# A change to a kernel

A Trainium2 kernel in Tile. Each change is traced through the code before it is run; then its result is given, and at the end why.

## The inputs

From the reference program:

~~~python
D_MODEL = 2048
BATCH = 1
SEQ = 256
DEPTH = 2
PLE_DIM = 256
N_EVEN = (DEPTH + 1) // 2
N_ODD = DEPTH // 2
CHUNK = 64
CONV_W = 4
EPS = 1e-6
A_DK = 128
A_WIDTH = D_MODEL // 2
A_HEADS = A_WIDTH // A_DK
A_DV = A_WIDTH // A_HEADS
A_QK = A_HEADS * A_DK
B_WIDTH = D_MODEL // 2
B_BLOCK = 128
B_BLOCKS = B_WIDTH // B_BLOCK
LRU_C = 8.0
C_DK = 128
C_DV = 256
C_WIDTH = D_MODEL
C_HEADS = C_WIDTH // C_DV
C_QK = C_HEADS * C_DK
EVEN_IN = 2 * A_QK + 2 * A_WIDTH + 2 * B_WIDTH
EVEN_MIX = A_WIDTH + B_WIDTH
ODD_IN = 2 * C_QK + 3 * C_WIDTH + 2 * C_HEADS
ODD_MIX = C_WIDTH
kernel_name = "hybrid_hgrn2_rglru_mlstm_trunk"
_drawn_inputs = setup_inputs
def setup_inputs(seed: int = 0) -> dict:
    key = jax.random.key(seed)
    ks = jax.random.split(key, 32)
    def nrm(k, shape, scale):
        return jax.random.normal(k, shape, jnp.float32) * scale
    u = jax.random.uniform(ks[12], (N_EVEN, B_WIDTH), jnp.float32, minval=0.9, maxval=0.999)
    a0 = u ** (1.0 / LRU_C)
    return {
        "x": nrm(ks[0], (BATCH, SEQ, D_MODEL), 1.0),
        "p": nrm(ks[1], (DEPTH, BATCH, SEQ, PLE_DIM), 1.0),
        "e_norm": 1.0 + nrm(ks[2], (N_EVEN, D_MODEL), 0.02),
        "e_w_in": nrm(ks[3], (N_EVEN, D_MODEL, EVEN_IN), D_MODEL ** -0.5),
        "a_lb_logits": nrm(ks[4], (N_EVEN + 1, A_QK), 0.1),
        "a_norm": 1.0 + nrm(ks[5], (N_EVEN, A_WIDTH), 0.02),
        "b_conv_w": nrm(ks[6], (N_EVEN, CONV_W, B_WIDTH), CONV_W ** -0.5),
        "b_conv_b": nrm(ks[7], (N_EVEN, B_WIDTH), 0.01),
        "b_w_r": nrm(ks[8], (N_EVEN, B_BLOCKS, B_BLOCK, B_BLOCK), B_BLOCK ** -0.5),
        "b_b_r": nrm(ks[9], (N_EVEN, B_WIDTH), 0.1),
        "b_w_i": nrm(ks[10], (N_EVEN, B_BLOCKS, B_BLOCK, B_BLOCK), B_BLOCK ** -0.5),
        "b_b_i": nrm(ks[11], (N_EVEN, B_WIDTH), 0.1),
        "b_lambda": jnp.log(a0) - jnp.log1p(-a0),
        "e_w_out": nrm(ks[13], (N_EVEN, EVEN_MIX, D_MODEL), EVEN_MIX ** -0.5),
        "o_norm": 1.0 + nrm(ks[14], (N_ODD, D_MODEL), 0.02),
        "o_w_in": nrm(ks[15], (N_ODD, D_MODEL, ODD_IN), D_MODEL ** -0.5),
        "c_conv_w": nrm(ks[16], (N_ODD, CONV_W, 2 * C_QK), CONV_W ** -0.5),
        "c_conv_b": nrm(ks[17], (N_ODD, 2 * C_QK), 0.01),
        "c_b_i": nrm(ks[18], (N_ODD, C_HEADS), 0.1),
        "c_b_f": jnp.linspace(3.0, 6.0, C_HEADS, dtype=jnp.float32)[None, :] + nrm(ks[19], (N_ODD, C_HEADS), 0.1),
        "c_norm": 1.0 + nrm(ks[20], (N_ODD, C_WIDTH), 0.02),
        "o_w_out": nrm(ks[21], (N_ODD, ODD_MIX, D_MODEL), ODD_MIX ** -0.5),
        "ple_w": nrm(ks[22], (DEPTH, PLE_DIM, D_MODEL), PLE_DIM ** -0.5),
        "ple_norm": 1.0 + nrm(ks[23], (DEPTH, D_MODEL), 0.02),
        "ple_gate_w": nrm(ks[24], (DEPTH, D_MODEL, D_MODEL), D_MODEL ** -0.5),
        "final_norm": 1.0 + nrm(ks[25], (D_MODEL,), 0.02),
    }
def setup_inputs(seed=0):
    import zlib
    import numpy as np
    out = dict(_drawn_inputs(seed))
    spreads = {}
    factors = {'e_norm': 4.76,
     'a_lb_logits': 8.0,
     'a_norm': 7.628,
     'b_conv_b': 4.057,
     'b_b_r': 8.0,
     'b_b_i': 8.0,
     'o_norm': 5.758,
     'c_conv_b': 200.0,
     'c_b_i': 64.0,
     'c_norm': 31.492,
     'ple_norm': 32.938,
     'final_norm': 20.155}
    for name, (base, spread) in spreads.items():
        noise = np.random.default_rng([zlib.crc32(name.encode()), seed]).standard_normal(out[name].shape)
        drawn = base * np.exp(spread * noise) if base else spread * noise
        out[name] = __import__('jax').numpy.asarray(drawn.astype(out[name].dtype))
    for name, factor in factors.items():
        out[name] = (out[name] * factor).astype(out[name].dtype)
    return out
~~~

## The kernel

This version passes the check below.

~~~python
from contextlib import ExitStack
import numpy as np
import concourse.bacc as bacc
import concourse.bass as bass
import concourse.tile as tile
from concourse import mybir
from concourse.bass_utils import run_bass_kernel_spmd
from concourse._compat import with_exitstack
F32 = mybir.dt.float32
F32R = mybir.dt.float32r
I32 = mybir.dt.int32
U32 = mybir.dt.uint32
AF = mybir.ActivationFunctionType
ALU = mybir.AluOpType
PSUM = bass.MemoryType.PSUM
P = 128
T = 256
D = 2048
KT = D // P
EPS = 1e-6
RSQRT_MAGIC = 0x5F3759DF
_PRM = [
    ("en", 16), ("on", 16), ("fn", 16), ("pn0", 16), ("pn1", 16),
    ("lg0", 8), ("lg1", 8), ("an", 8), ("bcw", 32), ("bcb", 8),
    ("bbr", 8), ("bbi", 8), ("lam", 8), ("ccw", 64), ("ccb", 16),
    ("cn", 16), ("cbi", 1), ("cbf", 1),
]
PRM = {}
_o = 0
for _n, _w in _PRM:
    PRM[_n] = (_o, _w)
    _o += _w
NPRM = _o
LEVELS = [1, 2, 4, 8, 16, 32, 64]
MASKED = [b for b in LEVELS if b < 32]
NCST = 128 + 64 * len(MASKED) + 256 + 64
@with_exitstack
def trunk(ctx: ExitStack, tc: tile.TileContext, a, out):
    nc = tc.nc
    v, s, gp, te, sy = nc.vector, nc.scalar, nc.gpsimd, nc.tensor, nc.sync
    cp = ctx.enter_context(tc.tile_pool(name="cp", bufs=1))
    wp = ctx.enter_context(tc.tile_pool(name="wp", bufs=4))
    ap = ctx.enter_context(tc.tile_pool(name="ap", bufs=12))
    hp = ctx.enter_context(tc.tile_pool(name="hp", bufs=4))
    tp = ctx.enter_context(tc.tile_pool(name="tp", bufs=2))
    pm = ctx.enter_context(tc.tile_pool(name="pm", bufs=3, space=PSUM))
    px = ctx.enter_context(tc.tile_pool(name="px", bufs=3, space=PSUM))
    pst = ctx.enter_context(tc.tile_pool(name="pst", bufs=2, space=PSUM))
    lanes = {}
    def start(lane, gen):
        lanes.setdefault(lane, []).append(gen)
    def step(lane):
        q = lanes.get(lane)
        while q:
            if next(q[0], lanes) is not lanes:
                return True
            q.pop(0)
        return False
    last = {}
    def pump():
        with ExitStack() as behind:
            for ins in [last[x] for x in ['act', 'dve'] if x in last]:
                behind.enter_context(tc.issue_after(ins))
            for lane in list(lanes):
                step(lane)
    def drain(*which):
        for lane in which:
            while step(lane):
                pass
    prm = cp.tile([P, NPRM], F32, name="prm")
    cst = cp.tile([P, NCST], F32, name="cst")
    ones = cp.tile([P, T], F32, name="ones")
    gp.memset(ones, 1.0)
    ident = cst[:, 0:128]
    c0 = 128
    lmask = {}
    for b in MASKED:
        lmask[b] = cst[:, c0:c0 + 64].bitcast(U32)
        c0 += 64
    tri2 = cst[:, c0:c0 + 256]
    c0 += 256
    sel8 = cst[:, c0:c0 + 64].rearrange("p (h m) -> p h m", m=8)
    def pc(name, i=0, n=None):
        o, w = PRM[name]
        return prm[:, o + i:o + i + (n or 1)]
    def pall(name):
        return pc(name, 0, PRM[name][1])
    def load_weights(src):
        parts = []
        for hf in range(2):
            raw = wp.tile([P, 1024], F32, name="raw", tag="raw", bufs=5)
            sy.dma_start(out=raw, in_=src[:, hf * 1024:(hf + 1) * 1024])
            hi = wp.tile([P, 1024], F32R, name="whi", tag="whi")
            lo = wp.tile([P, 1024], F32R, name="wlo", tag="wlo")
            with tc.high_priority(offset=400):
                last["act"] = s.copy(hi, raw).ins
                last["dve"] = v.tensor_tensor(out=lo, in0=raw, in1=hi.bitcast(F32), op=ALU.subtract).ins
            parts.append((hi, lo))
        return parts
    def split_act(src, name):
        hi = ap.tile([P, 512], F32R, name="ahi", tag="ahi")
        lo = ap.tile([P, 512], F32R, name="alo", tag="alo")
        s.copy(hi, src)
        v.tensor_tensor(out=lo, in0=src, in1=hi.bitcast(F32), op=ALU.subtract)
        return hi, lo
    def mm3(o, whi, wlo, xhi, xlo, first, end):
        te.matmul(o, whi, xhi, start=first, stop=False)
        te.matmul(o, whi, xlo, start=False, stop=False)
        last["pe"] = te.matmul(o, wlo, xhi, start=False, stop=end).ins
    def project(w, pair, act, which=(0, 1)):
        ps = pm.tile([P, 512], F32, name="mm", tag="mm")
        for j in which:
            parts = load_weights(w[2 * pair + j])
            for k in range(KT):
                hi, lo = parts[k // 8]
                c = (k % 8) * P
                ah, al = act[k // 2]
                t = (k % 2) * T
                mm3(ps[:, j * T:(j + 1) * T], hi[:, c:c + P], lo[:, c:c + P],
                    ah[:, t:t + T], al[:, t:t + T], k == 0, k == KT - 1)
                if k == 7:
                    pump()
        return ps
    def project_tok(w, j, act):
        ps = [pm.tile([P, 512], F32, name="mm", tag="mm") for _ in range(2)]
        for kq in range(4):
            parts = load_weights(w[4 * j + kq])
            for hf in range(2):
                for kk in range(4):
                    k = kq * 4 + kk
                    hi, lo = parts[kk // 2]
                    c = (kk % 2) * 512
                    ah, al = act[k // 2]
                    t = (k % 2) * T + hf * P
                    xh, xl = ah[:, t:t + P], al[:, t:t + P]
                    wh, wl = hi[:, c:c + 512], lo[:, c:c + 512]
                    te.matmul(ps[hf], xh, wh, start=(k == 0), stop=False)
                    te.matmul(ps[hf], xh, wl, start=False, stop=False)
                    last["pe"] = te.matmul(ps[hf], xl, wh, start=False, stop=(k == KT - 1)).ins
                if hf == 0:
                    pump()
        return ps
    def rsqrt(y):
        n = y.shape[0]
        t, r, yh = (tp.tile([8, T], F32, name=x, tag=x, bufs=1)[0:n, :] for x in ("rst", "rsr", "rsy"))
        newton(y, t, r, yh)
        return r
    def newton(y, t, r, yh):
        v.tensor_scalar(t.bitcast(I32), y.bitcast(I32), 1, None, op0=ALU.logical_shift_right)
        v.tensor_scalar(r.bitcast(I32), t.bitcast(I32), -1, RSQRT_MAGIC, op0=ALU.mult, op1=ALU.add)
        v.tensor_scalar(yh, y, -0.5, None, op0=ALU.mult)
        for _ in range(3):
            v.tensor_tensor(out=t, in0=r, in1=r, op=ALU.mult)
            v.tensor_tensor(out=t, in0=t, in1=yh, op=ALU.mult)
            v.scalar_tensor_tensor(r, t, 1.5, r, op0=ALU.add, op1=ALU.mult)
    def rsqrt_cols(y):
        t, r, yh = (tp.tile([P, 2], F32, name=n, tag=n) for n in ("rct", "rcr", "rcy"))
        newton(y, t, r, yh)
        return r
    def rs_tok(accs, final=False):
        st = [pst.tile([P, 512], F32, name="st", tag="st") for _ in range(2)]
        for i, x in enumerate(accs):
            for hf in range(2):
                te.matmul(st[hf][:, 0:1], x[:, hf * P:(hf + 1) * P], ones[:, 0:1],
                          start=(i == 0), stop=(i == len(accs) - 1))
        y = tp.tile([P, 2], F32, name="rsv2", tag="rsv2")
        for hf in range(2):
            v.tensor_scalar(y[:, hf:hf + 1], st[hf][:, 0:1], 1.0 / D, EPS, op0=ALU.mult, op1=ALU.add)
        if not final:
            return rsqrt_cols(y)
        r, t = (tp.tile([P, 2], F32, name=n, tag=n) for n in ("rcr", "rct"))
        s.activation(r, y, AF.Sqrt)
        v.reciprocal(r, r)
        v.tensor_tensor(out=t, in0=r, in1=r, op=ALU.mult)
        v.tensor_tensor(out=t, in0=t, in1=y, op=ALU.mult)
        v.tensor_scalar(t, t, -0.5, 1.5, op0=ALU.mult, op1=ALU.add)
        v.tensor_tensor(out=r, in0=t, in1=r, op=ALU.mult)
        return r
    def to_free(rt):
        dg = tp.tile([P, T], F32, name="dg", tag="dg", bufs=1)
        v.tensor_tensor(out=dg.rearrange("p (h t) -> p h t", h=2), in0=ident.unsqueeze(1).to_broadcast([P, 2, P]),
                        in1=rt.unsqueeze(2).to_broadcast([P, 2, P]), op=ALU.mult)
        st = pst.tile([P, 512], F32, name="st", tag="st")
        te.matmul(st[:, 0:T], ones[:, 0:P], dg, start=True, stop=True)
        return st[:, 0:T]
    def split8(x, name):
        n = x.shape[0]
        hi = tp.tile([8, T], F32R, name=name + "h", tag="s8h", bufs=1)[0:n, :]
        lo = tp.tile([8, T], F32R, name=name + "l", tag="s8l", bufs=1)[0:n, :]
        v.tensor_copy(hi, x)
        v.tensor_tensor(out=lo, in0=x, in1=hi.bitcast(F32), op=ALU.subtract)
        return hi, lo
    def spread(o, parts, h):
        n = parts[0].shape[0]
        w = identr[0:n, h:h + 1].to_broadcast([n, P])
        te.matmul(o, w, parts[0], start=True, stop=False)
        te.matmul(o, w, parts[1], start=False, stop=True)
    def halves(acc):
        return [acc[:, 0:T], acc[:, T:2 * T]]
    def free_copy(rt, name):
        ps = to_free(rt)
        rs = tp.tile([P, T], F32, name=name, tag="rsb")
        s.copy(rs, ps)
        return rs
    def add_square(eng, acc, src, first):
        if first:
            s.activation(acc, src, AF.Square)
        else:
            sq = tp.tile([P, 512], F32, name="sq", tag="sq")
            s.activation(sq, src, AF.Square)
            eng.tensor_tensor(out=acc, in0=acc, in1=sq, op=ALU.add)
    def normed(hq, rs, g, act):
        for j in range(8):
            n = tp.tile([P, 512], F32, name="hn", tag="hn")
            for i in range(2):
                k = 2 * j + i
                v.scalar_tensor_tensor(n[:, i * T:(i + 1) * T], hq[k // 4][:, (k % 4) * T:(k % 4 + 1) * T],
                                       pc(g, k), rs, op0=ALU.mult, op1=ALU.mult)
            act.append(split_act(n, "n"))
            if j % 2:
                yield
    def gained(src, g, j):
        n = tp.tile([P, 512], F32, name="hn", tag="hn")
        for i in range(2):
            k = 2 * j + i
            v.tensor_scalar(n[:, i * T:(i + 1) * T], src[:, i * T:(i + 1) * T], pc(g, k), None, op0=ALU.mult)
        return split_act(n, "g")
    def gate_split(w, pair, src, single):
        hi = ap.tile([P, 512], F32R, name="ahi", tag="ahi")
        lo = ap.tile([P, 512], F32R, name="alo", tag="alo")
        for c, n, ps in blocks(w, pair, act, single):
            th = tp.tile([P, 512], F32, name="th", tag="th")[:, 0:n]
            s.activation(th, ps, AF.Tanh, scale=0.5)
            v.scalar_tensor_tensor(th, th, 1.0, ps, op0=ALU.add, op1=ALU.mult)
            v.tensor_tensor(out=th, in0=th, in1=src()[:, c:c + n], op=ALU.mult)
            s.copy(hi[:, c:c + n], th)
            v.tensor_tensor(out=lo[:, c:c + n], in0=th, in1=hi[:, c:c + n].bitcast(F32), op=ALU.subtract)
        return hi, lo
    def pair_of(hq, j):
        return hq[j // 2][:, (j % 2) * 512:(j % 2 + 1) * 512]
    def load_p(i):
        praw = tp.tile([P, 512], F32, name="praw", tag="hn")
        sy.dma_start(out=praw, in_=a["pT"][i])
        return split_act(praw, "p")
    def ple(i, pact, pool, tag, between=None):
        ah, al = pact
        pls = []
        for b in range(2):
            parts = load_weights(a["pw"][2 * i + b])
            if b == 1 and between is not None:
                between()
            for j in range(4):
                ps = pm.tile([P, 512], F32, name="mm", tag="mm")
                hi, lo = parts[j // 2]
                for jj in range(2):
                    for k in range(2):
                        c = ((j % 2) * 4 + jj * 2 + k) * P
                        mm3(ps[:, jj * T:(jj + 1) * T], hi[:, c:c + P], lo[:, c:c + P],
                            ah[:, k * T:(k + 1) * T], al[:, k * T:(k + 1) * T], k == 0, k == 1)
                pl = pool.tile([P, 512], F32, name="pl", tag=tag, bufs=10 if tag == "qk" else 8)
                if j % 2:
                    v.tensor_copy(pl, ps)
                else:
                    s.copy(pl, ps)
                pls.append(pl)
        return pls
    def ple_norm(i, pls):
        acc = cp.tile([P, 512], F32, name="placc", tag="placc")
        for j, pl in enumerate(pls):
            add_square(gp, acc, pl, j == 0)
            if j % 4 == 3:
                yield
        for j, pl in enumerate(pls):
            for jj in range(2):
                o = pl[:, jj * T:(jj + 1) * T]
                v.tensor_scalar(o, o, pgh[i][:, 2 * j + jj:2 * j + jj + 1], None, op0=ALU.mult)
        yield
        rt = rs_tok(halves(acc))
        yield
        rs = free_copy(rt, "plrs")
        yield
        for j, pl in enumerate(pls):
            x3 = pl.rearrange("p (j t) -> p j t", j=2)
            gp.tensor_tensor(out=x3, in0=x3, in1=rs.unsqueeze(1).to_broadcast([P, 2, T]), op=ALU.mult)
            if j % 2:
                yield
    def finish_layer(hq, w_out, w_gate, y, pls, acc, g):
        act = []
        for j in range(8):
            for c, w, ps in blocks(w_out, j, y, j == 7):
                hh = pair_of(hq, j)[:, c:c + w]
                v.tensor_tensor(out=hh, in0=ps, in1=hh, op=ALU.add)
            act.append(split_act(pair_of(hq, j), "h"))
        drain("pl")
        nxt = []
        sqs = []
        warm = tp.tile([P, 1], F32, name="warm", tag="warm", bufs=1)
        for j in range(8):
            hh = pair_of(hq, j)
            for c, w, ps in blocks(w_gate, j, act, j == 7):
                th = tp.tile([P, 512], F32, name="th", tag="th")[:, 0:w]
                s.activation(th, ps, AF.Tanh, scale=0.5)
                v.scalar_tensor_tensor(th, th, 1.0, pls[j][:, c:c + w], op0=ALU.add, op1=ALU.mult)
                hc = hh[:, c:c + w]
                v.tensor_tensor(out=hc, in0=hc, in1=th, op=ALU.add)
                if j == 7:
                    sq = tp.tile([P, 512], F32, name="sq", tag="sq")[:, 0:w]
                    if g is None and c:
                        s.activation(warm, th[:, 0:1], AF.Sqrt, scale=0.0)
                    s.activation(sq, hc, AF.Square)
                    sqs.append(sq)
                if g is None:
                    k = 2 * j + c // T
                    for i in range(w // T):
                        o = hc[:, i * T:(i + 1) * T]
                        if j < 7:
                            continue
                        v.tensor_scalar(o, o, pc("fn", k + i), None, op0=ALU.mult)
            if j < 7:
                add_square(gp, acc, hh, j == 0)
            if g is not None:
                nxt.append(gained(hh, g, j))
            elif j < 7:
                for i in range(2):
                    o = hh[:, i * T:(i + 1) * T]
                    v.tensor_scalar(o, o, pc("fn", 2 * j + i), None, op0=ALU.mult)
        return nxt, halves(acc) + sqs
    def blocks(w, j, act, single):
        if not single:
            yield 0, 512, project(w, j, act)
        else:
            for c in range(2):
                yield c * T, T, project(w, j, act, (c,))[:, c * T:(c + 1) * T]
    def small(n, name, rows=P):
        return cp.tile([rows, n], F32, name=name)
    xq = []
    def load_x():
        sy.dma_start(out=prm, in_=a["prm"])
        for i in range(4):
            t = hp.tile([P, 1024], F32, name="hq", tag="h")
            xq.append(t)
            for c in range(0, 1024, 512):
                sy.dma_start(out=t[:, c:c + 512], in_=a["xT"][:, i * 1024 + c:i * 1024 + c + 512])
    l0 = ctx.enter_context(ExitStack())
    p0 = l0.enter_context(tc.tile_pool(name="p0", bufs=8))
    pls = ple(0, load_p(0), p0, "pl", load_x)
    identr = cp.tile([8, 8], F32R, name="identr")
    acc = cp.tile([P, 512], F32, name="acc", tag="acc")
    acth = []
    for j in range(8):
        acth.append(gained(pair_of(xq, j), "en", j))
        add_square(gp if j < 6 else v, acc, pair_of(xq, j), j == 0)
    pgh = []
    for i in range(2):
        t = small(16, f"pgh{i}")
        v.tensor_scalar(t, pall(f"pn{i}"), 0.5, None, op0=ALU.mult)
        pgh.append(t)
    norm = {}
    def finish_norm(accs, hq, g, act):
        norm["rt"] = rs_tok(accs)
        yield
        yield
        norm["rs"] = free_copy(norm["rt"], "hrs")
        yield
        yield from normed(hq, norm["rs"], g, act)
    act = []
    start("norm", finish_norm(halves(acc), xq, "en", act))
    mx, e0, e1, lb, omb, sp, ez, z2, pol, sp4, spm4, hbr, hbi, anh = (small(8, n) for n in (
        "mx", "e0", "e1", "lb", "omb", "sp", "ez", "z2", "pol", "sp4", "spm4", "hbr", "hbi", "anh"))
    cn4 = small(16, "cn4")
    def derive():
        sy.dma_start(out=cst, in_=a["cst"])
        v.tensor_copy(identr, ident[0:8, 0:8])
        yield
        yield
        v.tensor_tensor(out=mx, in0=pall("lg0"), in1=pall("lg1"), op=ALU.max)
        v.tensor_tensor(out=e0, in0=pall("lg0"), in1=mx, op=ALU.subtract)
        v.tensor_tensor(out=e1, in0=pall("lg1"), in1=mx, op=ALU.subtract)
        s.activation(e0, e0, AF.Exp)
        s.activation(e1, e1, AF.Exp)
        v.tensor_tensor(out=e1, in0=e0, in1=e1, op=ALU.add)
        v.reciprocal(e1, e1)
        v.tensor_tensor(out=lb, in0=e0, in1=e1, op=ALU.mult)
        v.tensor_scalar(omb, lb, -1.0, 1.0, op0=ALU.mult, op1=ALU.add)
        yield
        lam = pall("lam")
        s.activation(ez, lam, AF.Abs)
        s.activation(ez, ez, AF.Exp, scale=-1.0)
        v.tensor_scalar(z2, ez, 2.0, None, op0=ALU.add)
        v.reciprocal(z2, z2)
        v.tensor_tensor(out=ez, in0=ez, in1=z2, op=ALU.mult)
        v.tensor_tensor(out=z2, in0=ez, in1=ez, op=ALU.mult)
        v.tensor_scalar(pol, z2, 1.0 / 17.0, 1.0 / 15.0, op0=ALU.mult, op1=ALU.add)
        for c in (13, 11, 9, 7, 5, 3, 1):
            v.tensor_tensor(out=pol, in0=pol, in1=z2, op=ALU.mult)
            v.tensor_scalar(pol, pol, 1.0 / c, None, op0=ALU.add)
        v.tensor_tensor(out=pol, in0=pol, in1=ez, op=ALU.mult)
        v.tensor_scalar(sp, lam, -1.0, 0.0, op0=ALU.mult, op1=ALU.max)
        v.scalar_tensor_tensor(sp, pol, 2.0, sp, op0=ALU.mult, op1=ALU.add)
        v.tensor_scalar(sp4, sp, 4.0, None, op0=ALU.mult)
        v.tensor_scalar(spm4, sp, -4.0, None, op0=ALU.mult)
        v.tensor_scalar(hbr, pall("bbr"), 0.5, None, op0=ALU.mult)
        v.tensor_scalar(hbi, pall("bbi"), 0.5, None, op0=ALU.mult)
        v.tensor_scalar(anh, pall("an"), 0.5, None, op0=ALU.mult)
        v.tensor_scalar(cn4, pall("cn"), 0.25, None, op0=ALU.mult)
    start("par", derive())
    with tc.tile_pool(name="m0", bufs=2) as m0:
        ew = a["ew"]
        fs, qs, ks = [], [], []
        for g in range(2):
            f = m0.tile([P, 1024], F32, name="f", tag="f")
            k = m0.tile([P, 1024], F32, name="k", tag="k")
            q = m0.tile([P, 1024], F32, name="q", tag="q")
            fs.append(f)
            qs.append(q)
            ks.append(k)
        def f_proj(g):
            f, k = fs[g], ks[g]
            for j in range(2):
                ps = project(ew, 4 * g + j, act)
                c = j * 512
                s.activation(k[:, c:c + 512], ps, AF.Sigmoid, scale=-1.0)
                s.activation(f[:, c:c + 512], ps, AF.Sigmoid)
                for i in range(2):
                    hd = 4 * g + 2 * j + i
                    fi = f[:, c + i * T:c + (i + 1) * T]
                    v.tensor_scalar(fi, fi, omb[:, hd:hd + 1], lb[:, hd:hd + 1], op0=ALU.mult, op1=ALU.add)
        def q_proj(g):
            q = qs[g]
            for j in range(2):
                ps = project(ew, 4 * g + 2 + j, act)
                sg = tp.tile([P, 512], F32, name="th", tag="th")
                s.activation(sg, ps, AF.Sigmoid)
                for i in range(2):
                    hd = 4 * g + 2 * j + i
                    v.scalar_tensor_tensor(q[:, j * 512 + i * T:j * 512 + (i + 1) * T], ps[:, i * T:(i + 1) * T],
                                           omb[:, hd:hd + 1], sg[:, i * T:(i + 1) * T], op0=ALU.mult, op1=ALU.mult)
        res = {}
        def attention(g):
            f, q, k = fs[g], qs[g], ks[g]
            A = m0.tile([P, 8, P], F32, name="A", tag="A", bufs=1)
            Ac = m0.tile([P, 4, P], F32, name="Ac", tag="Ac", bufs=1)
            yield
            for b in range(2):
                ps = px.tile([P, 512], F32, name="mx", tag="mx")
                for c in range(4):
                    o = (b * 4 + c) * P
                    te.matmul(ps[:, c * P:(c + 1) * P], k[:, o:o + P], q[:, o:o + P], start=True, stop=True)
                v.tensor_tensor(out=A[:, b * 4:b * 4 + 4, :], in0=ps.rearrange("p (c t) -> p c t", c=4),
                                in1=ident.unsqueeze(1).to_broadcast([P, 4, P]), op=ALU.mult)
            v.tensor_tensor(out=q, in0=q, in1=f, op=ALU.mult)
            yield
            tot = f
            for B in LEVELS:
                ps = px.tile([P, 512], F32, name="mx", tag="mx")
                for c in range(8):
                    o = c * P
                    if B >= 32:
                        for x in range(0, P, 2 * B):
                            te.matmul(ps[x:x + B, c * 64:c * 64 + B], k[:, o + x:o + x + B],
                                      q[:, o + x + B:o + x + 2 * B], start=True, stop=True)
                    else:
                        te.matmul(ps[:, c * 64:(c + 1) * 64], k[:, o:o + P],
                                  q[:, o:o + P].rearrange("p (n two b) -> p n two b", two=2, b=B)[:, :, 1, :],
                                  start=True, stop=True)
                n = 512 // B
                tv = tot.rearrange("p (n two) -> p n two", two=2)
                qv = q.rearrange("p (n two b) -> p n two b", two=2, b=B)[:, :, 1, :]
                kv = k.rearrange("p (n two b) -> p n two b", two=2, b=B)[:, :, 0, :]
                v.tensor_tensor(out=qv, in0=qv, in1=tv[:, :, 0:1].to_broadcast([P, n, B]), op=ALU.mult)
                v.tensor_tensor(out=kv, in0=kv, in1=tv[:, :, 1:2].to_broadcast([P, n, B]), op=ALU.mult)
                if B < 64:
                    nt = m0.tile([P, n], F32, name=f"tot{B}", tag=f"tot{B}", bufs=1)
                    v.tensor_tensor(out=nt, in0=tv[:, :, 0], in1=tv[:, :, 1], op=ALU.mult)
                    tot = nt
                if B >= 32:
                    for x in range(0, P, 2 * B):
                        v.tensor_copy(A[x:x + B, :, x + B:x + 2 * B],
                                      ps.rearrange("p (c b) -> p c b", c=8)[x:x + B, :, 0:B])
                else:
                    v.copy_predicated(
                        A.rearrange("p c (n two b) -> p c n two b", two=2, b=B)[:, :, :, 1, :],
                        lmask[B].rearrange("p (n b) -> p n b", b=B).unsqueeze(1).to_broadcast([P, 8, 64 // B, B]),
                        ps.rearrange("p (c n b) -> p c n b", c=8, b=B))
                yield
            ps = px.tile([P, 512], F32, name="mx", tag="mx")
            for c in range(4):
                te.matmul(ps[:, c * P:(c + 1) * P], k[:, c * T:c * T + P], q[:, c * T + P:(c + 1) * T],
                          start=True, stop=True)
            s.copy(Ac.rearrange("p c t -> p (c t)"), ps)
            yield
            yield from read_out(g, A, Ac, vts[g])
        def i_proj(g):
            ps = project_tok(a["ei"], g, acth)
            vt = hp.tile([P, 1024], F32, name="vt", tag="h")
            for hf in range(2):
                s.activation(vt[:, hf * 512:(hf + 1) * 512], ps[hf], AF.Copy, scale=norm["rt"][:, hf:hf + 1])
            return vt
        def read_out(g, A, Ac, vt):
            o = hp.tile([P, 1024], F32, name="o", tag="h")
            st = pst.tile([P, 512], F32, name="st", tag="st")
            sqs = []
            for j in range(2):
                ps = px.tile([P, 512], F32, name="mx", tag="mx")
                for i in range(2):
                    c = 2 * j + i
                    v0 = vt[:, c * P:(c + 1) * P]
                    v1 = vt[:, 512 + c * P:512 + (c + 1) * P]
                    te.matmul(ps[:, i * T:i * T + P], v0, A[:, 2 * c, :], start=True, stop=True)
                    te.matmul(ps[:, i * T + P:(i + 1) * T], v0, Ac[:, c, :], start=True, stop=False)
                    te.matmul(ps[:, i * T + P:(i + 1) * T], v1, A[:, 2 * c + 1, :], start=False, stop=True)
                s.copy(o[:, j * 512:(j + 1) * 512], ps)
                sq = tp.tile([P, 512], F32, name="sq", tag="sq")
                s.activation(sq, ps, AF.Square)
                sqs.append(sq)
            yield
            for c in range(4):
                te.matmul(st[0:4, 0:T], sel8[:, c, 0:4], sqs[c // 2][:, (c % 2) * T:(c % 2 + 1) * T],
                          start=(c == 0), stop=(c == 3))
            y = tp.tile([8, T], F32, name="rsv", tag="rsv", bufs=1)[0:4, :]
            v.tensor_scalar(y, st[0:4, 0:T], 1.0 / 128, EPS, op0=ALU.mult, op1=ALU.add)
            r = split8(rsqrt(y), "r")
            yield
            yield
            for j in range(2):
                ps = px.tile([P, 512], F32, name="mx", tag="mx")
                for i in range(2):
                    spread(ps[:, i * T:(i + 1) * T], r, 2 * j + i)
                for i in range(2):
                    c = 2 * j + i
                    oc = o[:, c * T:(c + 1) * T]
                    v.scalar_tensor_tensor(oc, oc, anh[:, 4 * g + c:4 * g + c + 1], ps[:, i * T:(i + 1) * T],
                                           op0=ALU.mult, op1=ALU.mult)
            res["o", g] = o
        def xb_proj(r):
            xc = m0.tile([P, 1024], F32, name="xc", tag="q")
            for j in range(2):
                ps = project(ew, 8 + 2 * r + j, act)
                for i in range(2):
                    b = 4 * r + 2 * j + i
                    conv(xc[:, (2 * j + i) * T:(2 * j + i + 1) * T], ps[:, i * T:(i + 1) * T], "bcw", 8, "bcb", b)
            return xc
        def rg_lru(r, xc):
            bw = m0.tile([P, 2, 512], F32, name="bw", tag="bw", bufs=1)
            sy.dma_start(out=bw, in_=a["bw"][r])
            av = m0.tile([P, 1024], F32, name="av", tag="f")
            tt = m0.tile([P, 1024], F32, name="tt", tag="k")
            it = m0.tile([P, 1024], F32, name="it", tag="it", bufs=1)
            yield
            for j in range(2):
                for w, (dst, bias) in enumerate(((av, hbr), (it, hbi))):
                    ps = px.tile([P, 512], F32, name="mx", tag="mx")
                    for i in range(2):
                        c = 2 * j + i
                        te.matmul(ps[:, i * T:(i + 1) * T], bw[:, w, c * P:(c + 1) * P], xc[:, c * T:(c + 1) * T],
                                  start=True, stop=True)
                    for i in range(2):
                        c = 2 * j + i
                        s.activation(dst[:, c * T:(c + 1) * T], ps[:, i * T:(i + 1) * T], AF.Tanh, scale=0.5,
                                     bias=bias[:, 4 * r + c:4 * r + c + 1])
                yield
            for c in range(4):
                b = 4 * r + c
                cc = slice(c * T, (c + 1) * T)
                s.activation(tt[:, cc], av[:, cc], AF.Tanh, scale=sp4[:, b:b + 1], bias=sp4[:, b:b + 1])
                s.activation(av[:, cc], av[:, cc], AF.Exp, scale=spm4[:, b:b + 1], bias=spm4[:, b:b + 1])
            v.scalar_tensor_tensor(it, it, 1.0, xc, op0=ALU.add, op1=ALU.mult)
            for j in range(2):
                sq = tp.tile([P, 512], F32, name="sq", tag="sq")
                jj = slice(j * 512, (j + 1) * 512)
                s.activation(sq, av[:, jj], AF.Square)
                v.scalar_tensor_tensor(tt[:, jj], sq, 1.0, tt[:, jj], op0=ALU.add, op1=ALU.mult)
            yield
            s.activation(tt, tt, AF.Sqrt, scale=1.0 / 16.0)
            v.tensor_tensor(out=it, in0=it, in1=tt, op=ALU.mult)
            v.memset(av.rearrange("p (c t) -> p c t", t=T)[:, :, 0:1], 0.0)
            v.tensor_tensor_scan(tt, av, it, 0.0, op0=ALU.mult, op1=ALU.add)
            res["h", r] = tt
        def gate_mul(w, pair, what, j):
            return gate_split(w, pair, lambda: res[what, j // 2][:, (j % 2) * 512:(j % 2 + 1) * 512],
                              what == "o" and j == 3)
        def conv(dst, ps, wname, nb, bname, b):
            s.activation(dst, ps, AF.Identity, scale=pc(wname, 3 * nb + b), bias=pc(bname, b))
            for k in range(2, -1, -1):
                sh = 3 - k
                v.scalar_tensor_tensor(dst[:, sh:T], ps[:, 0:T - sh], pc(wname, k * nb + b), dst[:, sh:T],
                                       op0=ALU.mult, op1=ALU.add)
        vts = [i_proj(0), i_proj(1)]
        drain("norm", "par")
        start("pl", ple_norm(0, pls))
        f_proj(0)
        q_proj(0)
        start("att", attention(0))
        f_proj(1)
        q_proj(1)
        start("att", attention(1))
        start("rg", rg_lru(0, xb_proj(0)))
        start("rg", rg_lru(1, xb_proj(1)))
        y = [gate_mul(ew, 12 + j, "h", j) for j in range(2)]
        drain("rg")
        y += [gate_mul(ew, 12 + j, "h", j) for j in range(2, 4)]
        y += [gate_mul(ew, 16 + j, "o", j) for j in range(2)]
        drain("att")
        y += [gate_mul(ew, 16 + j, "o", j) for j in range(2, 4)]
    hq = []
    for i in range(4):
        t = hp.tile([P, 1024], F32, name="hq", tag="h")
        gp.dma_start(out=t, in_=a["xT"][:, i * 1024:(i + 1) * 1024])
        hq.append(t)
    acc = cp.tile([P, 512], F32, name="acc", tag="acc")
    acth, accs = finish_layer(hq, a["eo"], a["g0"], y, pls, acc, "on")
    l0.close()
    act = []
    start("norm", finish_norm(accs, hq, "on", act))
    with tc.tile_pool(name="m1", bufs=2) as m1:
        qk = {}
        def qk_proj(j):
            ps = project(a["oqk"], j, act)
            d = m1.tile([P, 512], F32, name="qk", tag="qk", bufs=10)
            for i in range(2):
                b = 2 * j + i
                dst = d[:, i * T:(i + 1) * T]
                pi = ps[:, i * T:(i + 1) * T]
                s.activation(dst, pi, AF.Identity, scale=pc("ccw", 48 + b), bias=pc("ccb", b))
                for k in range(2, -1, -1):
                    sh = 3 - k
                    v.scalar_tensor_tensor(dst[:, sh:T], pi[:, 0:T - sh], pc("ccw", k * 16 + b), dst[:, sh:T],
                                           op0=ALU.mult, op1=ALU.add)
            th = tp.tile([P, 512], F32, name="th", tag="th")
            s.activation(th, d, AF.Tanh, scale=0.5)
            v.scalar_tensor_tensor(d, th, 1.0, d, op0=ALU.add, op1=ALU.mult)
            return d
        vts = []
        for j in range(4):
            psv = project_tok(a["ov"], j, acth)
            vt = m1.tile([P, 2, 512], F32, name="vt", tag="vt", bufs=4)
            for hf in range(2):
                s.activation(vt[:, hf, :], psv[hf], AF.Copy, scale=norm["rt"][:, hf:hf + 1])
            vts.append(vt)
        drain("norm")
        gr = m1.tile([P, KT, 16], F32, name="gr", bufs=1)
        sy.dma_start(out=gr, in_=a["ogf"])
        ps = pm.tile([P, 512], F32, name="mm", tag="mm")
        for hf in range(2):
            hi = wp.tile([P, 1024], F32R, name="whi", tag="whi")
            lo = wp.tile([P, 1024], F32R, name="wlo", tag="wlo")
            gp.memset(hi.bitcast(F32), 0.0)
            gp.memset(lo.bitcast(F32), 0.0)
            h3 = hi.rearrange("p (k c) -> p k c", c=P)
            l3 = lo.rearrange("p (k c) -> p k c", c=P)
            for w in range(2):
                src = gr[:, hf * 8:(hf + 1) * 8, w * 8:(w + 1) * 8]
                s.copy(h3[:, :, w * 32:w * 32 + 8], src)
                v.tensor_tensor(out=l3[:, :, w * 32:w * 32 + 8], in0=src,
                                in1=hi.bitcast(F32).rearrange("p (k c) -> p k c", c=P)[:, :, w * 32:w * 32 + 8],
                                op=ALU.subtract)
            for kk in range(8):
                k = hf * 8 + kk
                ah, al = act[k // 2]
                t = (k % 2) * T
                mm3(ps[:, 0:T], hi[:, kk * P:(kk + 1) * P], lo[:, kk * P:(kk + 1) * P],
                    ah[:, t:t + T], al[:, t:t + T], k == 0, k == KT - 1)
        def t8(name):
            return m1.tile([8, T], F32, name=name, bufs=1)
        li, xf, ab, Bc, Mx = (t8(n) for n in ("li", "xf", "ab", "Bc", "Mx"))
        lf, av, enm = xf, li, Bc
        aT = m1.tile([P, 16], F32, name="aT", bufs=1)
        pM = []
        def gate_stats(ps):
            cbi = prm[0:8, PRM["cbi"][0]:PRM["cbi"][0] + 1]
            cbf = prm[0:8, PRM["cbf"][0]:PRM["cbf"][0] + 1]
            s.activation(li, ps[0:8, 0:T], AF.Identity, bias=cbi)
            s.activation(xf, ps[32:40, 0:T], AF.Identity)
            v.tensor_scalar(xf, xf, cbf, None, op0=ALU.add)
            s.activation(ab, xf, AF.Abs)
            s.activation(ab, ab, AF.Exp, scale=-1.0)
            v.tensor_scalar(ab, ab, 1.0, None, op0=ALU.add)
            s.activation(ab, ab, AF.Ln)
            v.scalar_tensor_tensor(lf, xf, 0.0, ab, op0=ALU.min, op1=ALU.subtract)
            v.tensor_tensor_scan(Bc, ones[0:8, :], lf, 0.0, op0=ALU.mult, op1=ALU.add)
            v.tensor_tensor(out=av, in0=li, in1=Bc, op=ALU.subtract)
            v.tensor_tensor_scan(Mx, ones[0:8, :], av, 0.0, op0=ALU.mult, op1=ALU.max)
            v.tensor_tensor(out=enm, in0=Bc, in1=Mx, op=ALU.add)
            s.activation(enm, enm, AF.Exp, scale=-1.0)
            pM.append(split8(Mx, "Mx"))
            yield
            yield
            px_ = px.tile([P, 512], F32, name="mx", tag="mx")
            for hf in range(2):
                te.matmul(px_[:, hf * 8:hf * 8 + 8], av[:, hf * P:(hf + 1) * P], ident[0:8, 0:8],
                          start=True, stop=True)
            v.tensor_copy(aT, px_[:, 0:16])
        start("mix", gate_stats(ps))
        SC = 0.25 * 128.0 ** -0.5
        nums = []
        acc8 = []
        def head_sums(j):
            for i in range(2):
                hd = 2 * j + i
                te.matmul(acc8[1], sel8[:, hd, :], sqs8[hd][:, 0:T], start=(hd == 0), stop=(hd == 7))
        sqs8 = []
        def mix(j):
            if j:
                head_sums(j - 1)
            ps = px.tile([P, 512], F32, name="mx", tag="mx")
            for i in range(2):
                spread(ps[:, i * T:(i + 1) * T], pM[0], 2 * j + i)
            p3 = ps.rearrange("p (i t) -> p i t", i=2)
            wt = m1.tile([P, 2, 384], F32, name="wt", tag="wt", bufs=1)
            v.tensor_tensor(out=wt[:, :, 0:T], in0=tri2.unsqueeze(1).to_broadcast([P, 2, T]), in1=p3, op=ALU.subtract)
            v.tensor_tensor(out=wt[:, :, T:384], in0=tri2[:, 0:P].unsqueeze(1).to_broadcast([P, 2, P]),
                            in1=p3[:, :, P:T], op=ALU.subtract)
            for i in range(2):
                hd = 2 * j + i
                s.activation(wt[:, i, 0:T], wt[:, i, 0:T], AF.Exp, bias=aT[:, hd:hd + 1])
                s.activation(wt[:, i, T:384], wt[:, i, T:384], AF.Exp, bias=aT[:, 8 + hd:9 + hd])
            yield
            yield
            scw = m1.tile([P, 2, 384], F32, name="scw", tag="scw", bufs=2)
            for i in range(2):
                q, k = qk[j][:, i * T:(i + 1) * T], qk[4 + j][:, i * T:(i + 1) * T]
                sc = px.tile([P, 512], F32, name="mx", tag="mx")
                te.matmul(sc[:, 0:T], k[:, 0:P], q, start=True, stop=True)
                te.matmul(sc[:, T:384], k[:, P:T], q[:, P:T], start=True, stop=True)
                v.scalar_tensor_tensor(scw[:, i, :], sc[:, 0:384], SC, wt[:, i, :], op0=ALU.mult, op1=ALU.mult)
            yield
            if j == 0:
                acc8.extend(pst.tile([P, 512], F32, name="st", tag="st")[0:8, 0:T] for _ in range(2))
            den = acc8[0]
            vt = vts[j]
            for i in range(2):
                hd = 2 * j + i
                sw = scw[:, i, :]
                te.matmul(den, sel8[:, hd, :], sw[:, 0:T], start=(hd == 0), stop=False)
                te.matmul(den[:, P:T], sel8[:, hd, :], sw[:, T:384], start=False, stop=(hd == 7))
                ps = px.tile([P, 512], F32, name="mx", tag="mx")
                for e in range(2):
                    c = i * T + e * P
                    te.matmul(ps[:, e * T:(e + 1) * T], vt[:, 0, c:c + P], sw[:, 0:T], start=True, stop=False)
                    te.matmul(ps[:, e * T + P:(e + 1) * T], vt[:, 1, c:c + P], sw[:, T:384], start=False, stop=True)
                nm = m1.tile([P, 512], F32, name="num", tag="qk", bufs=10)
                s.copy(nm, ps)
                sq = tp.tile([P, 512], F32, name="sq", tag="sq")
                s.activation(sq, ps, AF.Square)
                gp.tensor_tensor(out=sq[:, 0:T], in0=sq[:, 0:T], in1=sq[:, T:512], op=ALU.add)
                sqs8.append(sq)
                nums.append(nm)
            yield
        def mix_norm():
            head_sums(3)
            den, n2 = acc8
            dd = ab
            s.activation(dd, den, AF.Abs)
            v.tensor_tensor(out=dd, in0=dd, in1=enm, op=ALU.max)
            v.tensor_scalar(dd, dd, 1e21, EPS ** 0.5, op0=ALU.min, op1=ALU.mult)
            v.tensor_tensor(out=dd, in0=dd, in1=dd, op=ALU.mult)
            v.scalar_tensor_tensor(dd, n2, 1.0 / 256, dd, op0=ALU.mult, op1=ALU.add)
            r = split8(rsqrt(dd), "r")
            yield
            yield
            for j in range(4):
                ps = px.tile([P, 512], F32, name="mx", tag="mx")
                for i in range(2):
                    spread(ps[:, i * T:(i + 1) * T], r, 2 * j + i)
                for i in range(2):
                    hd = 2 * j + i
                    for e in range(2):
                        n = nums[hd][:, e * T:(e + 1) * T]
                        v.scalar_tensor_tensor(n, n, cn4[:, 2 * hd + e:2 * hd + e + 1], ps[:, i * T:(i + 1) * T],
                                               op0=ALU.mult, op1=ALU.mult)
                if j % 2:
                    yield
        for j in range(4):
            qk[j] = qk_proj(j)
            qk[4 + j] = qk_proj(4 + j)
            start("mix", mix(j))
        start("mix", mix_norm())
        held = []
        for j in range(8):
            ps = project(a["oog"], j, act)
            th = m1.tile([P, 512], F32, name="tho", tag="vt", bufs=4)
            s.activation(th, ps, AF.Tanh, scale=0.5)
            held.append((j, th))
            if j == 3:
                drain("mix")
            if j >= 3:
                for jj, t in held:
                    v.scalar_tensor_tensor(nums[jj], t, 1.0, nums[jj], op0=ALU.add, op1=ALU.mult)
                held = []
        pact = load_p(1)
        y = []
        for j in range(8):
            y.append(gate_split(a["oz"], j, lambda: nums[j], False))
        pls = ple(1, pact, m1, "qk")
        start("pl", ple_norm(1, pls))
        acc = cp.tile([P, 512], F32, name="acc", tag="acc")
        _, accs = finish_layer(hq, a["oo"], a["g1"], y, pls, acc, None)
        rsp = to_free(rs_tok(accs, True))
        rs = tp.tile([P, T], F32, name="frs", tag="rsb")
        s.copy(rs, rsp)
        for j in (0, 7, 1, 2, 6, 3, 4, 5):
            hh = pair_of(hq, j)
            eng, r = (gp, rs) if j >= 6 else (v, rsp)
            h3 = hh.rearrange("p (i t) -> p i t", i=2)
            eng.tensor_tensor(out=h3, in0=h3, in1=r.unsqueeze(1).to_broadcast([P, 2, T]), op=ALU.mult)
            sy.dma_start(out=out[:, j * 512:(j + 1) * 512], in_=hh)
def _fm(w):
    n = w.shape[1] // P
    return np.ascontiguousarray(w.reshape(KT, P, n, P).transpose(2, 1, 0, 3).reshape(n, P, KT * P))
def _tm(w):
    n = w.shape[1] // 512
    return np.ascontiguousarray(w.reshape(4, 4, P, n, 512).transpose(3, 0, 2, 1, 4).reshape(n * 4, P, 2048))
def _cols(x):
    return np.ascontiguousarray(x.reshape(-1, P).T)
def _const():
    c = np.zeros((P, NCST), np.float32)
    c[:, 0:128] = np.eye(P, dtype=np.float32)
    o = 128
    si = np.arange(P)[:, None]
    j = np.arange(64)[None, :]
    for b in MASKED:
        c[:, o:o + 64] = (si // (2 * b) == j // b) & ((si // b) % 2 == 0)
        o += 64
    c[:, o:o + P] = np.where(si <= np.arange(P)[None, :], 0.0, -1e30)
    o += 256
    for h in range(8):
        c[:, o + h * 8 + h] = 1.0
    return c
def layout(x, p, e_norm, e_w_in, a_lb_logits, a_norm, b_conv_w, b_conv_b, b_w_r, b_b_r, b_w_i, b_b_i, b_lambda,
           e_w_out, o_norm, o_w_in, c_conv_w, c_conv_b, c_b_i, c_b_f, c_norm, o_w_out, ple_w, ple_norm,
           ple_gate_w, final_norm):
    prm = np.zeros((P, NPRM), np.float32)
    def put(name, arr):
        o, w = PRM[name]
        prm[:, o:o + w] = _cols(arr)
    put("en", e_norm[0])
    put("on", o_norm[0])
    put("fn", final_norm)
    put("pn0", ple_norm[0])
    put("pn1", ple_norm[1])
    put("lg0", a_lb_logits[0])
    put("lg1", a_lb_logits[1])
    put("an", a_norm[0])
    put("bcw", b_conv_w[0])
    put("bcb", b_conv_b[0])
    put("bbr", b_b_r[0])
    put("bbi", b_b_i[0])
    put("lam", b_lambda[0])
    put("ccw", c_conv_w[0])
    put("ccb", c_conv_b[0])
    put("cn", c_norm[0])
    prm[0:8, PRM["cbi"][0]] = c_b_i[0]
    prm[0:8, PRM["cbf"][0]] = c_b_f[0]
    w = e_w_in[0]
    q, f, i, za, xb, zb = (w[:, c * 1024:(c + 1) * 1024] for c in range(6))
    order = [f[:, :512], q[:, :512], f[:, 512:], q[:, 512:], xb, zb, za]
    wo = e_w_out[0]
    bw = np.stack([b_w_r[0].reshape(2, 4, P, P), b_w_i[0].reshape(2, 4, P, P)], axis=1)
    ow = o_w_in[0]
    return {
        "xT": np.ascontiguousarray(x[0].T.reshape(KT, P, T).transpose(1, 0, 2).reshape(P, KT * T)),
        "pT": np.ascontiguousarray(p[:, 0].transpose(0, 2, 1).reshape(2, 2, P, T).transpose(0, 2, 1, 3)
                                   .reshape(2, P, 512)),
        "prm": prm,
        "cst": _const(),
        "ew": np.concatenate([_fm(o) for o in order]),
        "ei": _tm(i),
        "bw": np.ascontiguousarray(bw.transpose(0, 3, 1, 2, 4).reshape(2, P, 2, 512)),
        "eo": _fm(np.concatenate([wo[1024:], wo[:1024]])),
        "oqk": _fm(ow[:, 0:2048]),
        "ov": _tm(ow[:, 2048:4096]),
        "oog": _fm(ow[:, 4096:6144]),
        "oz": _fm(ow[:, 6144:8192]),
        "ogf": np.ascontiguousarray(ow[:, 8192:8208].reshape(KT, P, 16).transpose(1, 0, 2)),
        "oo": _fm(o_w_out[0]),
        "g0": _fm(ple_gate_w[0]),
        "g1": _fm(ple_gate_w[1]),
        "pw": np.ascontiguousarray(ple_w.reshape(2, 2, P, 2, 8, P).transpose(0, 3, 2, 4, 1, 5).reshape(4, P, 2048)),
    }
def kernel(**inputs):
    arrays = layout(**{k: np.asarray(val) for k, val in inputs.items()})
    nc = bacc.Bacc("TRN2", target_bir_lowering=False, num_devices=1)
    args = {k: nc.dram_tensor(f"in_{k}_dram", arr.shape, mybir.dt.from_np(arr.dtype), kind="ExternalInput").ap()
            for k, arr in arrays.items()}
    out = nc.dram_tensor("out_0_dram", (P, KT * T), F32, kind="ExternalOutput").ap()
    with tile.TileContext(nc) as tc:
        trunk(tc, args, out)
    r = run_bass_kernel_spmd(nc, [{f"in_{k}_dram": arr for k, arr in arrays.items()}], core_ids=[0])
    got = r.results[0]["out_0_dram"]
    return np.ascontiguousarray(got.reshape(P, KT, T).transpose(2, 1, 0).reshape(1, T, D))
~~~

## The check

Each version is built for the chip and then run in the instruction-level simulator with its race detector on. The run must end, and the outputs must be finite and agree with the reference within bounds. A version can fail by a data race, a semaphore race, a deadlock, NaN or inf, wrong values, a read of memory that it has not written, or a refusal by the build. The simulator fills memory that was never written with NaN and refuses most reads of bytes that still belong to an earlier tile. Tile gives a tile its slot at its first write; tiles of one tag take their slots in the order in which the code first writes them, while other ready work may be reordered; a deadlock over slots is found when the kernel is built.

## Change 1, to the kernel above

~~~diff
--- before.py
+++ after.py
@@ -59,7 +59,7 @@
     last = {}
     def pump():
         with ExitStack() as behind:
-            for ins in [last[x] for x in ['act', 'dve'] if x in last]:
+            for ins in last.values():
                 behind.enter_context(tc.issue_after(ins))
             for lane in list(lanes):
                 step(lane)
@@ -121,9 +121,11 @@
                 if k == 7:
                     pump()
         return ps
-    def project_tok(w, j, act):
+    def project_tok(w, j, act, before=None):
         ps = [pm.tile([P, 512], F32, name="mm", tag="mm") for _ in range(2)]
         for kq in range(4):
+            if before is not None:
+                before(kq)
             parts = load_weights(w[4 * j + kq])
             for hf in range(2):
                 for kk in range(4):
@@ -334,22 +336,23 @@
     def small(n, name, rows=P):
         return cp.tile([rows, n], F32, name=name)
     xq = []
-    def load_x():
-        sy.dma_start(out=prm, in_=a["prm"])
-        for i in range(4):
-            t = hp.tile([P, 1024], F32, name="hq", tag="h")
-            xq.append(t)
-            for c in range(0, 1024, 512):
-                sy.dma_start(out=t[:, c:c + 512], in_=a["xT"][:, i * 1024 + c:i * 1024 + c + 512])
     l0 = ctx.enter_context(ExitStack())
     p0 = l0.enter_context(tc.tile_pool(name="p0", bufs=8))
-    pls = ple(0, load_p(0), p0, "pl", load_x)
+    m0_scope = ExitStack()
+    m0 = m0_scope.enter_context(tc.tile_pool(name="m0", bufs=2))
+    pls = ple(0, load_p(0), p0, "pl", lambda: sy.dma_start(out=prm, in_=a["prm"]))
     identr = cp.tile([8, 8], F32R, name="identr")
     acc = cp.tile([P, 512], F32, name="acc", tag="acc")
     acth = []
-    for j in range(8):
-        acth.append(gained(pair_of(xq, j), "en", j))
-        add_square(gp if j < 6 else v, acc, pair_of(xq, j), j == 0)
+    def load_x(i):
+        t = m0.tile([P, 1024], F32, name="xq", tag="fq"[i % 2])
+        sy.dma_start(out=t, in_=a["xT"][:, i * 1024:(i + 1) * 1024])
+        xq.append(t)
+        for j in (2 * i, 2 * i + 1):
+            acth.append(gained(pair_of(xq, j), "en", j))
+            add_square(gp if j < 6 else v, acc, pair_of(xq, j), j == 0)
+        if i == 3:
+            start("norm", finish_norm(halves(acc), xq, "en", act))
     pgh = []
     for i in range(2):
         t = small(16, f"pgh{i}")
@@ -364,7 +367,6 @@
         yield
         yield from normed(hq, norm["rs"], g, act)
     act = []
-    start("norm", finish_norm(halves(acc), xq, "en", act))
     mx, e0, e1, lb, omb, sp, ez, z2, pol, sp4, spm4, hbr, hbi, anh = (small(8, n) for n in (
         "mx", "e0", "e1", "lb", "omb", "sp", "ez", "z2", "pol", "sp4", "spm4", "hbr", "hbi", "anh"))
     cn4 = small(16, "cn4")
@@ -404,7 +406,7 @@
         v.tensor_scalar(anh, pall("an"), 0.5, None, op0=ALU.mult)
         v.tensor_scalar(cn4, pall("cn"), 0.25, None, op0=ALU.mult)
     start("par", derive())
-    with tc.tile_pool(name="m0", bufs=2) as m0:
+    with m0_scope:
         ew = a["ew"]
         fs, qs, ks = [], [], []
         for g in range(2):
@@ -491,8 +493,10 @@
             yield
             yield from read_out(g, A, Ac, vts[g])
         def i_proj(g):
-            ps = project_tok(a["ei"], g, acth)
+            ps = project_tok(a["ei"], g, acth, None if g else load_x)
             vt = hp.tile([P, 1024], F32, name="vt", tag="h")
+            while "rt" not in norm:
+                step("norm")
             for hf in range(2):
                 s.activation(vt[:, hf * 512:(hf + 1) * 512], ps[hf], AF.Copy, scale=norm["rt"][:, hf:hf + 1])
             return vt
~~~

### Trace

1. The diff, hunk by hunk.
   - `pump()`: the loop over `['act', 'dve']` becomes `last.values()`, which adds `last["pe"]`.
   - `project_tok` gains `before`, called with `kq` ahead of each `load_weights`.
   - `load_x` loses the `hp` tiles (tag `h`) and the `prm` transfer. It now takes an index, puts x into `m0` tiles of tags `f` and `q`, and does `gained` and `add_square` for two pairs. On `i == 3` it starts the norm lane.
   - `m0` is opened before `ple`, through `m0_scope`, and `ple`'s `between` becomes the `prm` transfer alone.
   - The early `start("norm", ...)` is removed, and `with m0_scope:` replaces the old `with`.
   - `i_proj` passes `load_x` for g = 0 and steps the norm lane until `rt` exists.

2. Names and closures. `load_x` uses `acc`, `acth`, `finish_norm`, `act`, `m0` and `xq`. It is defined before `finish_norm` and `act = []`, but first called from `vts = [i_proj(0), i_proj(1)]`, after all of them are bound. The later `acc = cp.tile(...)` and `acthh`-style rebindings come from `finish_layer`, well after the last call. In that list the rebound name is `acth` itself; no other spelling exists in the code. `act` is still the list that `normed` appends to. Names resolve.

3. Is `prm` written before it is read? `ple` runs `between()` at b = 1, issuing `sy.dma_start(out=prm, ...)`. The first readers in code are the `pgh` instructions, then `gained` in `load_x(0)`. Both are traced after that write, so Tile orders them on it.

4. Does each product find its x? In `project_tok`, trip kq uses `act[k // 2]` with k = 4kq..4kq+3, that is entries 2kq and 2kq+1.
   - kq = 0: `load_x(0)` appends `xq[0]`, and j = 0, 1 give `acth[0..1]`; the matmuls read 0 and 1.
   - kq = 2: `load_x(2)` gives entries 4 and 5; read 4 and 5.
   - kq = 3: entries 6 and 7 likewise.
   `pair_of(xq, j)` takes `hq[j // 2]`, which is `xq[i]` just appended, columns 0:512 or 512:1024 of 1024. The source slice is 1024 columns of 4096 and matches the tile. g = 1 passes `None` and finds all eight entries. The odd-layer call leaves `before` at its default.

5. Tags `f` and `q`, two slots each. `"fq"[i % 2]` gives f, q, f, q, so x fills exactly two slots of each. The tiles `fs` and `qs` are created earlier by `m0.tile`, before the x tiles. Does that order hand them slots first? A slot is given at first write; `f_proj(0)` writes `f` only after `drain("norm", "par")`, by which time every x write and every `normed` read is traced. So f0 takes the slot of xq0 after its releases, f1 that of xq2, q0 and q1 likewise. The last readers of x are in `normed`, ahead of those writes in code, so the wait can be met. The shapes are equal at 4096 bytes per partition.

6. Tag `h`, four slots. The order of first writes is now vt0, vt1, o0, o1, then the four reloaded `hq`. hq0 needs vt0 released, whose last readers sit in `read_out(0)`; hq2 needs o0, read by `gate_split`. All are traced before the reload.

7. Tags `ahi`/`alo`, 12 slots. `load_p(0)` takes one and is done after `ple`. `acth` takes eight; three fresh slots remain, plus the one from p. Act pairs 0 to 3 fit without touching `acth`. Pair 4 needs `acth[0]` released, whose last reader is `i_proj(1)` at kq = 0. When is pair 4 written? The norm lane starts at kq = 3 of g = 0.
   - That trip's pump runs `rs_tok` to the first yield.
   - g = 1 pumps: kq 0 the empty yield, kq 1 `free_copy`, kq 2 pairs 0 and 1, kq 3 pairs 2 and 3.
   - Pairs 4 to 7 come in the drain, after `i_proj(1)`. Their readers' releases lie earlier in code. No cycle.

8. Does the `while` loop end, and does it find `rt`? The pump at kq = 3 of g = 0 already steps norm, and `norm["rt"] = rs_tok(accs)` is before the first yield. The loop body is skipped. For g = 1 `rt` exists.

9. Is `rs_tok` reading a complete `acc`? `halves(acc)` is passed after j = 6 and 7 were added in `load_x(3)`. `acc` starts with an ACT Square at j = 0, then Pool adds to j = 5, then Vector adds. Every step writes one tracked tile, and each add also reads it. The Pool operands are in SBUF; the Trainium skill bars that engine from PSUM only. `sq` uses two slots, each released by its add.

10. `ident` in `to_free`: `derive`'s first step issues the `cst` transfer. The `par` lane is now inserted before `norm`, and the kq = 0 pump of g = 0 steps it. `free_copy` comes five pumps later. `omb` and `lb` come at kq = 2, the rest at kq = 3; the drain covers anything left.

11. The new PE edge. Can `issue_after(last["pe"])` close a loop? The edge goes from a lane's matmul to a matmul traced before it. Data edges also point backward, and step 5 to 7 show slot waits do too, so code order itself is a valid schedule. For `rs_tok` at kq = 3: its two `st` matmuls follow the hf = 0 matmul, which needs `acth[7]`, `whi` and `wlo`, none of which depends on the lane.

12. PSUM `mm`, three slots. `i_proj(0)` holds two, `i_proj(1)` needs two: one is free and one waits on the `vt` activations. Those need `rt`, which needs the `st` matmuls, traced ahead of `i_proj(1)`. The chain runs backward and closes. `pst` has two slots, both free then.

13. Pool scopes. p0 opens, then m0; `with m0_scope` closes m0 at its old place and `l0.close()` later closes p0, so the nesting is last in, first out as before. Both pools coexisted already at these sizes; no tag or slot count grows, so no sum is needed. `cp` tiles made afterward belong to a pool opened earlier.

14. Step 2's odd phrase on spelling has no bearing; the rebound names are `acth` and `acc`, both after the last `load_x`. Weighing: no fault found. The riskiest new access is the reuse of the x slots by `f_proj(0)`, closed by `drain("norm", "par")` ahead of it together with Tile's release waits. The forecast is that the version passes, with the scheduler's handling of the extra PE edge as the remaining doubt.

Verdict before the run: it passes the check (chance of passing: 90 in 100).

### Result

The version passed the check.

## Why change 1 passed

A near version deadlocked:

~~~text
DeadlockException: Deadlock detected!
Tile vt_564 (needed by I-565, InstActivation from kernel.py::499) is waiting for a slot of tag 'h' of pool 'hp' (bufs=4); all of that tag's slots are held by hq_269, hq_327, hq_385, hq_452.
Tile bw_2686 (needed by I-2687, InstDMACopy from kernel.py::547) is waiting for a slot of tag 'bw' (without tag= or offset=, a tile's tag is its name) of pool 'm0' (bufs=1); all of that tag's slots are held by bw_2325.
Tile whi_649 (needed by I-651, InstTensorCopy from kernel.py::96) is waiting for a slot of tag 'whi' (without tag= or offset=, a tile's tag is its name) of pool 'wp' (bufs=4); all of that tag's slots are held by whi_571, whi_577, whi_607, whi_613.
[cut]
~~~

From that version to this one:

~~~diff
--- before.py
+++ after.py
@@ -339,4 +339,6 @@
     l0 = ctx.enter_context(ExitStack())
     p0 = l0.enter_context(tc.tile_pool(name="p0", bufs=8))
+    m0_scope = ExitStack()
+    m0 = m0_scope.enter_context(tc.tile_pool(name="m0", bufs=2))
     pls = ple(0, load_p(0), p0, "pl", lambda: sy.dma_start(out=prm, in_=a["prm"]))
     identr = cp.tile([8, 8], F32R, name="identr")
@@ -344,5 +346,5 @@
     acth = []
     def load_x(i):
-        t = hp.tile([P, 1024], F32, name="hq", tag="h")
+        t = m0.tile([P, 1024], F32, name="xq", tag="fq"[i % 2])
         sy.dma_start(out=t, in_=a["xT"][:, i * 1024:(i + 1) * 1024])
         xq.append(t)
@@ -405,5 +407,5 @@
         v.tensor_scalar(cn4, pall("cn"), 0.25, None, op0=ALU.mult)
     start("par", derive())
-    with tc.tile_pool(name="m0", bufs=2) as m0:
+    with m0_scope:
         ew = a["ew"]
         fs, qs, ks = [], [], []
~~~

The easiest place to break is `vt = hp.tile([P, 1024], F32, name="vt", tag="h")` in `i_proj(0)`, now that x is loaded inside `project_tok`. The line that keeps it right is `t = m0.tile([P, 1024], F32, name="xq", tag="fq"[i % 2])`: x fills two slots of `f` and two of `q`, so vt0 and vt1 find `h` free.

In the near version x sat in `h`. Its message shows `vt_564` waiting while `hq_269`, `hq_327`, `hq_385`, `hq_452` hold all four slots. `normed` must read x before a release, but its first pairs come at the kq = 2 pump of g = 1, behind that trip's weight copies through `issue_after`. By id order `whi_571` to `whi_613` are likely g = 1's trips 0 and 1, and `whi_649` trip 2. Their release needs matmuls into g = 1's second `mm` tile, the fourth against `bufs=3`, which waits for the vt0 activations. That likely closes the cycle; the `bw` line is likely downstream.

Here `f_proj(0)` first rewrites x's slots after `drain("norm", "par")`, so the slot waits on x's tiles point backward in the code. The rule, slots at first write and in code order per tag, is stated with the check. In the starting kernel the earlier norm start put `normed` pairs 0 and 1 before vt0's write.

On a chip. No chip run of this version is shown, and a pass in the simulator leaves that open.

The trace in hindsight. Steps 5, 6, 7 and 12 together decided it: x in `f`/`q`, vt first in `h`, `normed` pairs spread over g = 1's pumps, and the `mm` chain through the vt activations.

Step 14 is false in "the rebound names are `acth` and `acc`": among the names `load_x` uses, `act` is also rebound, by the `act = []` after `l0.close()`. That too follows the last `load_x` call, so nothing changes. Step 2's "rebindings come from `finish_layer`" fits `acth` only; `acc` is rebound by its own `cp.tile`.

Step 11 is false in "its two `st` matmuls": `rs_tok` issues four, two into each of its two `st` tiles. It is also false in "code order itself is a valid schedule". Once eight `act` pairs and `y[0]` to `y[3]` fill the 12 `ahi` slots, `y[4]` waits for an `act` pair that the projection for `y[7]`, later in the code, still reads. That projection can run first, because `th` and `mm` have slots enough, and the change does not touch those lines.

The counts of pumps, `ahi` slots and `mm` slots hold on recount. The result settles the doubt left open about the added PE edge: the build finds no cycle with it.

To carry over. When a load is moved into a projection, check whether its tiles' last readers are traced before the first write of the same tag that needs their slot, and if not, follow `issue_after` edges and PSUM slots when looking for a cycle.
